# A change to a kernel

A Trainium2 kernel in Tile. Each change is traced through the code before it is run; then its result is given, and at the end why.

## The inputs

From the reference program:

~~~python
D_MODEL = 1024
BATCH = 1
SEQ = 512
DEPTH = 2
DEC_BATCH = 8
DEC_SEQ = 8
PAST_LEN = 4096
PAGE_SIZE = 128
N_MIXERS = 2
N_A = (DEPTH + 1) // 2
N_B = DEPTH // 2
A_WIDTH = 2 * D_MODEL
A_CONV = 3
B_WIDTH = 2 * D_MODEL
B_CONV = 4
B_HEADS = 4
B_DK = B_WIDTH // B_HEADS
B_DV = B_WIDTH // B_HEADS
B_CHUNK = 64
RMS_EPS = 1e-6
LN_EPS = 1e-5
kernel_name = "hybrid_shortconv_mlstm_step"
_drawn_inputs = setup_inputs
def setup_inputs(seed: int = 0) -> dict:
    key = jax.random.key(seed)
    ks = jax.random.split(key, 24)
    f32 = jnp.float32
    def nrm(k, shape, scale):
        return jax.random.normal(k, shape, f32) * scale
    ig_bias = nrm(ks[19], (N_B, B_HEADS), 0.1)
    fg_bias = jnp.linspace(3.0, 6.0, B_HEADS, dtype=f32)[None, :] + nrm(ks[20], (N_B, B_HEADS), 0.01)
    return {
        'x_prompt': nrm(ks[0], (BATCH, SEQ, D_MODEL), 1.0),
        'x_sample': nrm(ks[1], (DEC_BATCH, DEC_SEQ, D_MODEL), 1.0),
        'state_conv_a': nrm(ks[2], (N_A, DEC_BATCH, A_CONV - 1, A_WIDTH), 1.0),
        'state_conv_b': nrm(ks[3], (N_B, DEC_BATCH, B_CONV - 1, B_WIDTH), 1.0),
        'state_C': nrm(ks[4], (N_B, DEC_BATCH, B_HEADS, B_DK, B_DV), B_DK ** -0.5),
        'state_n': nrm(ks[5], (N_B, DEC_BATCH, B_HEADS, B_DK), B_DK ** -0.5),
        'state_m': nrm(ks[6], (N_B, DEC_BATCH, B_HEADS), 1.0),
        'norm_w': 1.0 + nrm(ks[7], (DEPTH, D_MODEL), 0.02),
        'final_norm_w': 1.0 + nrm(ks[8], (D_MODEL,), 0.02),
        'a_w_in': nrm(ks[9], (N_A, D_MODEL, 4 * A_WIDTH), D_MODEL ** -0.5),
        'a_conv_w': nrm(ks[10], (N_A, A_CONV, A_WIDTH), A_CONV ** -0.5),
        'a_w_out': nrm(ks[11], (N_A, A_WIDTH, D_MODEL), A_WIDTH ** -0.5),
        'b_w_in': nrm(ks[12], (N_B, D_MODEL, 2 * B_WIDTH), D_MODEL ** -0.5),
        'b_conv_w': nrm(ks[13], (N_B, B_CONV, B_WIDTH), B_CONV ** -0.5),
        'b_conv_b': nrm(ks[14], (N_B, B_WIDTH), 0.02),
        'b_w_q': nrm(ks[15], (N_B, B_WIDTH, B_HEADS * B_DK), B_WIDTH ** -0.5),
        'b_w_k': nrm(ks[16], (N_B, B_WIDTH, B_HEADS * B_DK), B_WIDTH ** -0.5),
        'b_w_v': nrm(ks[17], (N_B, B_WIDTH, B_HEADS * B_DV), B_WIDTH ** -0.5),
        'b_w_if': nrm(ks[18], (N_B, 3 * B_WIDTH, 2 * B_HEADS), (3 * B_WIDTH) ** -0.5),
        'b_b_if': jnp.concatenate([ig_bias, fg_bias], axis=-1),
        'b_skip': 1.0 + nrm(ks[21], (N_B, B_WIDTH), 0.02),
        'b_onorm_w': 1.0 + nrm(ks[22], (N_B, B_WIDTH), 0.02),
        'b_w_out': nrm(ks[23], (N_B, B_WIDTH, D_MODEL), B_WIDTH ** -0.5),
    }
def setup_inputs(seed=0):
    import zlib
    import numpy as np
    out = dict(_drawn_inputs(seed))
    spreads = {}
    factors = {}
    for name, (base, spread) in spreads.items():
        noise = np.random.default_rng([zlib.crc32(name.encode()), seed]).standard_normal(out[name].shape)
        drawn = base * np.exp(spread * noise) if base else spread * noise
        out[name] = __import__('jax').numpy.asarray(drawn.astype(out[name].dtype))
    for name, factor in factors.items():
        out[name] = (out[name] * factor).astype(out[name].dtype)
    return out
~~~

## The kernel

This version passes the check below. Parts that the changes do not touch are left out, as marked.

~~~python
from collections import deque
from contextlib import ExitStack, nullcontext
import numpy as np
import concourse.bass as bass
from concourse import mybir
F32 = mybir.dt.float32
F32R = mybir.dt.float32r
BF16 = mybir.dt.bfloat16
AF = mybir.ActivationFunctionType
ALU = mybir.AluOpType
PSUM = bass.MemoryType.PSUM
DRAM = bass.MemoryType.DRAM
P = 128
D = 1024
W = 2048
KD = D // P
NW = W // P
NH = 4
NP = 512
NS = 64
NT = NP + NS
# ... lines 22 to 29 left out
    COLS[_name] = _n
    _n += _cnt
NCOL = _n
CST = {}
_n = 0
for _name, _cnt in (("ident", 128), ("ones", 128), ("causal", 128), ("smask", 256), ("sel", 64),
                    ("seln", 4), ("gmask", 4), ("k_low", 1), ("v_low", 1), ("v_one", 2)):
# ... lines 37 to 43 stand in the diff
H0 = 4
H1 = 2
WARM2 = 14
LAG = 6
AHEAD = 2
FH = 2
SECOND = tuple(range(3, 14, 2))
# ... lines 51 to 56 left out
def trunk(tc, io):
    nc = tc.nc
    ctx = ExitStack()
    with ctx:
        act = ctx.enter_context(tc.tile_pool(name="act", bufs=N_SLOT))
        wpool = ctx.enter_context(tc.tile_pool(name="wpool", bufs=2))
        const = ctx.enter_context(tc.tile_pool(name="const", bufs=1))
        small = ctx.enter_context(tc.tile_pool(name="small", bufs=2))
        accs = [None, None]
        bank_tag = ["b1"]
        def accumulators(name, blocks=None):
            for i in (1,) if blocks is None else (1, 0):
                if accs[i] is not None:
                    accs[i][0].close()
                    accs[i] = None
            for i in (0, 1) if blocks else (1,):
                stack = ctx.enter_context(ExitStack())
                accs[i] = stack, stack.enter_context(tc.tile_pool(name=f"{name}{i}", bufs=4, space=PSUM))
        loads = {}
        def load_buffers(tag, name, bufs=None):
            for t in ("C", "raw") if tag == "raw" else ("C",):
                if t in loads:
                    loads.pop(t)[0].close()
            stack = ctx.enter_context(ExitStack())
            loads[tag] = stack, stack.enter_context(tc.tile_pool(name=name, bufs=1)), bufs
        def load_tile(name, tag):
            uid[0] += 1
            return loads[tag][1].tile([P, 2, 512], F32, name=f"{name}{uid[0]}", tag=tag, bufs=loads[tag][2])
        dram = ctx.enter_context(tc.tile_pool(name="dram", bufs=1, space=DRAM))
        uid = [0]
        layer0 = [False]
        def X(n=NT, name="x"):
            if not layer0[0]:
                return T(n, name=name)
            uid[0] += 1
            return loads["C"][1].tile([P, n], F32, name=f"{name}{uid[0]}", tag="X", bufs=7)
        def T(n=NT, dt=F32, name="t"):
            uid[0] += 1
            SLOTS[f"{name}{uid[0]}"] = n
            return act.tile([P, n], dt, name=f"{name}{uid[0]}", tag="T")
        def R(n=NT, name="r"):
            return T(n, F32R, name)
        def mm(name="mm"):
            uid[0] += 1
            return accs[1][1].tile([P, 1024], F32, name=f"{name}{uid[0]}", tag="mm", bufs=2)
        def block(name="blk"):
            uid[0] += 1
            return accs[0][1].tile([P, 512], F32, name=f"{name}{uid[0]}", tag="blk", bufs=4)[:, 0:HT]
        def bank(name="b"):
            uid[0] += 1
            return accs[bank_tag[0] == "b1"][1].tile([P, 512], F32, name=f"{name}{uid[0]}", tag=bank_tag[0], bufs=4)
        def S(shape, dt=F32, name="s", bufs=2):
            uid[0] += 1
            return small.tile(shape, dt, name=f"{name}{uid[0]}", tag=name, bufs=bufs)
        def flat(acc, n=NT):
            return acc[:, 256:256 + n]
        load = nc.sync.dma_start
# ... lines 114 to 120 left out
        def c(name, a=0, b=None):
            o, n = CST[name]
            return cst[:, o + a:o + (n if b is None else b)]
        last_hi, last_act = [], [None]
        def split(src, scale=None, n=NT):
            hi, lo = R(n, "hi"), R(n, "lo")
            if scale is None:
                nc.scalar.copy(hi, src)
                nc.vector.tensor_tensor(lo, src, hi.bitcast(F32), ALU.subtract)
            else:
                last_hi[:] = [nc.scalar.activation(hi, src, AF.Copy, scale=scale).ins]
                nc.vector.scalar_tensor_tensor(lo, src, scale, hi.bitcast(F32), ALU.mult, ALU.subtract)
            return hi, lo
        latest = [None]
        def later_load(**kw):
            with tc.issue_after(latest[0]):
                load(**kw)
        work = deque()
        def run(n=1):
            for _ in range(min(n, len(work))):
                work.popleft()()
# ... lines 142 to 147 left out
        def tick(us):
            if clock[1] is not None:
# ... lines 150 to 155 left out
        def weight_tile():
            return load_tile("wr", "raw").rearrange("p a (k x) -> p (a k) x", x=P)
        def split_weights(raw, i, keep=False):
            if keep:
                hi, lo = [R(512, n).rearrange("p (k x) -> p k x", x=P) for n in ("kh", "kl")]
            else:
                uid[0] += 1
                hi = wpool.tile([P, 4, P], F32R, name=f"wh{uid[0]}", tag="hi", bufs=4)
                lo = wpool.tile([P, 4, P], F32R, name=f"wl{uid[0]}", tag="lo", bufs=4)
            last_act[0] = nc.scalar.copy(hi, raw[:, 4 * i:4 * i + 4, :]).ins
            nc.vector.tensor_tensor(lo, raw[:, 4 * i:4 * i + 4, :], hi.bitcast(F32), ALU.subtract)
            return hi, lo
        def raw_weights(chunk):
            raw = weight_tile()
            latest[0] = load(out=raw, in_=io["wts"][chunk]).ins
            return raw
        def weights(chunk, keep=False, raw=None):
            if raw is None:
                raw = raw_weights(chunk)
            return [split_weights(raw, i, keep) for i in range(2)]
        def step(acc, w, xs, k, first, last, parts=HALVES):
            hi, lo = w[k // 4]
            xh, xl = xs[k]
            for p, (a, x) in enumerate(((hi, xh), (hi, xl), (lo, xh))):
# ... lines 180 to 182 left out
        def products(acc, w, xs, first, last, pops=(), parts=HALVES, hook=None):
            fence = nullcontext
            for k in range(8):
                if hook and hook[0] == k:
                    ins = hook[1]()
                    fence = lambda: tc.issue_after(ins)
                with fence():
                    step(acc, w, xs, k, first, last, parts)
                if k in pops:
                    run()
                tick(0.735 if len(parts) == 2 else 0.36)
        def gemm(chunk0, nchunk, xs, pops=()):
            acc = mm("acc")
            for c_ in range(nchunk):
                products(acc, weights(chunk0 + c_), xs[8 * c_:8 * c_ + 8], c_ == 0, c_ == nchunk - 1, pops)
# ... lines 198 to 205 stand in the diff
        def mixed(xa, xb):
            a, b = T(name="fa"), T(name="fb")
            nc.vector.tensor_tensor(a[:, 0:HT], xa[:, 0:HT], xa[:, HT:NT], ALU.subtract)
            nc.vector.tensor_tensor(a[:, HT:NT], xb[:, HT:NT], a[:, 0:HT], ALU.add)
            nc.vector.tensor_tensor(b[:, 0:HT], xa[:, HT:NT], xb[:, HT:NT], ALU.subtract)
            nc.vector.tensor_tensor(b[:, HT:NT], xb[:, 0:HT], a[:, HT:NT], ALU.subtract)
            return split(a), split(b)
        def blocks_of(a, b, b11, xb):
            (ah, al), (bh, bl), (xh, xl) = a, b, xb
            f, g = slice(0, HT), slice(HT, NT)
            return {"t1": (ah[:, f], al[:, f]), "t2": (ah[:, g], al[:, g]), "t3": (bh[:, f], bl[:, f]),
                    "t4": (bh[:, g], bl[:, g]), "b11": b11, "b21": (xh[:, f], xl[:, f]), "b22": (xh[:, g], xl[:, g])}
        def forms(xa, xb):
            a, b = mixed(xa, xb)
            o = R(name="hl")
            nc.scalar.copy(o[:, 0:HT], xa[:, 0:HT])
# ... lines 222 to 277 stand in the diff
                tt(p, p, m5, ALU.subtract)
                tt(o22, o22, p, ALU.add)
                tt(o12, o12, u, ALU.subtract)
                tt(o12, o12, bw, ALU.add)
                tt(o11, o11, bx, ALU.add)
                tt(o21, o21, by, ALU.add)
                return
            if xs is None:
                tt(o22, p, m5, ALU.subtract)
                nc.scalar.copy(o11, bx)
# ... lines 288 to 301 stand in the diff
            tt(o22, o22 if mid else bv, m5, ALU.subtract)
            for go in mid[3:]:
                go()
# ... lines 305 to 332 stand in the diff
            else:
                q = T(name="sq")
                nc.scalar.activation(q, x, AF.Square)
                eng.tensor_tensor(ssq, ssq, q, ALU.add)
        last_diag, last_sum = [], []
        def rms_columns(ssq, b, fast=False):
            n = ssq[0].shape[1] // b
            sums = bank("sums")[0:b, 0:n]
            for j, t in enumerate(ssq):
                for i in range(n):
                    last_sum[:] = [nc.tensor.matmul(sums[:, i:i + 1], t[:, b * i:b * i + b], c("ones", 0, 1), start=(i + j == 0),
                                                    stop=(i == n - 1 and j == len(ssq) - 1), skip_group_check=True).ins]
            m = S([P, 4], name="ms")[0:b, 0:n]
            nc.vector.tensor_scalar(m, sums, 1.0 / D, 1e-6, ALU.mult, ALU.add)
            r = S([P, 4], name="rs")[0:b, 0:n]
            if fast:
                nc.scalar.activation(r, sums, AF.Abs_reciprocal_sqrt, bias=col("eps")[0:b, :], scale=1.0 / D)
                t = S([P, 4], name="ts")[0:b, 0:n]
                nc.vector.scalar_tensor_tensor(t, r, -0.5, m, ALU.mult, ALU.mult)
                nc.vector.tensor_tensor(t, t, r, ALU.mult)
                nc.vector.scalar_tensor_tensor(r, t, 1.5, r, ALU.add, ALU.mult)
# ... lines 354 to 356 left out
        def rms_spread(r):
            b, n = r.shape
            diag = T(b * n, name="diag")[0:b, :].rearrange("p (i t) -> p i t", t=b)
            acc = bank("rms")[:, 0:b * n]
            for i in range(n):
                last_diag[:] = [nc.vector.tensor_scalar(diag[:, i, :], ident[0:b, 0:b], r[:, i:i + 1], None, ALU.mult).ins]
                last_sum[:] = [nc.tensor.matmul(acc[:, b * i:b * i + b], c("ones")[0:b, :], diag[:, i, :],
                                                start=True, stop=True).ins]
            return acc
        def conv_steps(cv, u, ext, taps):
            n = len(taps)
            h = n - 1
            cs = cv[:, NP:NT].rearrange("p (b t) -> p b t", t=8)
            def first():
                nc.scalar.activation(cv, u, AF.Copy, scale=taps[h])
                nc.vector.tensor_copy(ext[:, :, h:h + 8], u[:, NP:NT].rearrange("p (b t) -> p b t", t=8))
            def tap(s):
                nc.vector.scalar_tensor_tensor(cv[:, s:NP], u[:, 0:NP - s], taps[h - s], cv[:, s:NP],
                                               ALU.mult, ALU.add)
                nc.vector.scalar_tensor_tensor(cs, ext[:, :, h - s:h - s + 8], taps[h - s], cs, ALU.mult, ALU.add)
# ... lines 377 to 380 left out
        load(out=cols, in_=io["cols"])
# ... lines 382 to 385 left out
        def warm_up(n):
            b = bank("warm")
            for _ in range(n):
                ins = nc.tensor.matmul(b[:, 0:256], warm[:, 0:128], warm, start=True, stop=True).ins
            return ins
        accumulators("acc0", False)
        load_buffers("raw", "raw0", 4)
        load_buffers("C", "scratch0")
        layer0[0] = True
        warm_up(WARM)
        nc.scalar.preload_act_table_set("silu_and_others")
        xs, h1, w01 = [], [], [[], []]
        raw01 = [weight_tile() for _ in range(2)]
        for k in range(KD):
            x = T(name="x")
            latest[0] = load(out=x, in_=io["xT"][k]).ins
            xs.append(x)
            if k in (0, 3):
                for c_ in range(2):
                    i = 4 * (k // 3)
                    latest[0] = load(out=raw01[c_][:, i:i + 4, :], in_=io["wts"][c_][:, i:i + 4, :]).ins
        acc01 = [mm("acc") for _ in range(2)]
        for k in range(KD):
            h1.append(split(xs[k], col("norm0", k)))
# ... lines 410 to 428 left out
        fs = []
        def first_blocks(j):
            for x, i in ((xs[2 * j], 2 * j), (xs[2 * j + 1], 2 * j + 1)):
                nc.vector.tensor_scalar(x, x, col("norm0", i), None, ALU.mult)
            b11 = [x[:, 0:HT] for x in h1[2 * j]]
            fs.append(blocks_of(*mixed(xs[2 * j], xs[2 * j + 1]), b11, h1[2 * j + 1]))
        raw_product(acc01[0])
        with tc.issue_after(raw_product(acc01[1])):
            w3 = weights(3)
            for k in range(NSQ, KD):
                sumsq(ssq, xs[k], False)
# ... lines 440 to 444 left out
        for i in range(2):
            nc.scalar.copy(rb[:, 288 * i:288 * i + 288], rms_spread(rc[i]))
# ... lines 447 to 453 left out
        for f in range(NW):
            if f % 4 == 0:
                ext = T(320, name="ext")
                load(out=ext, in_=io["exa"][f // 4])
            ext_f = ext[:, 80 * (f % 4):80 * (f % 4) + 80].rearrange("p (b t) -> p b t", t=10)
            u, cv = T(name="u"), T(name="cv")
            def gated(u=u, c_=cx[0], x=cx[1]):
                nc.vector.tensor_tensor(c_, c_, rb2, ALU.mult)
                nc.vector.tensor_tensor(u, x, c_, ALU.mult)
# ... lines 463 to 465 left out
            work.append(gated)
            work.extend(conv_steps(cv, u, ext_f, [col("ca0", f), col("ca1", f), col("ca2", f)]))
            work.append(saved)
            second = f in SECOND
            if second:
                block_weights(4 * f + 2, 4 * f + 3)
            zb = [raw_weights(4 * f + i) for i in (2, 3)] if f and not second else None
            if f + 1 < NW:
                cx = [T(name="cx") if f < 11 else X(name="cx") for _ in range(2)]
            if f == 0:
                for i in range(2):
                    acc = mm("acc")
                    products(acc, weights(4 + i), h1, True, True)
                    nc.scalar.copy(cx[i], flat(acc))
                    if i:
                        block_weights(8, 9)
# ... lines 482 to 484 left out
                mark(h1[0][0][:, 0:P], h1[0][0][:, 0:HT])
            elif f + 1 < NW:
                block_pair(4 * f + 4, 4 * f + 5, fs, None, *cx, False, pops=1)
            run(len(work))
            if 0 < f < NW - 2:
                block_weights(4 * f + 8, 4 * f + 9)
            def product(i):
                if f == 0:
                    return raws[i]
                acc = mm("acc")
                products(acc, weights(4 * f + i, raw=zb[i - 2]), h1, True, True)
                return flat(acc)
            z = T(name="z")
            if second:
                b_ = T(name="b")
                block_pair(4 * f + 2, 4 * f + 3, fs, None, z, b_, False)
                za = z
            else:
                za = product(2)
            nc.vector.tensor_tensor(z, za, rb, ALU.mult)
            nc.scalar.activation(z, z, AF.Silu)
            nc.vector.tensor_tensor(cv, b_ if second else product(3), cv, ALU.mult)
            nc.vector.tensor_tensor(cv, cv, z, ALU.mult)
            ya.append(split(cv))
            if f % 4 == 3:
                store(out=io["exa_out"][f // 4], in_=ext)
        load_buffers("C", "states1", 4)
        layer0[0] = False
        store(out=io["cpa_out"], in_=cpa)
        x1s = dram.tile([KD, P, NT], F32, name="x1s")
        ssq = T(name="ssq")
        h2 = []
        for m in range(KD):
            acc = gemm(64 + 2 * m, 2, ya)
            x = T(name="x")
            load(out=x, in_=io["xT"][m])
            nc.vector.tensor_tensor(x, flat(acc), x, ALU.add)
            store(out=x1s[m], in_=x)
            h2.append(split(x, col("norm1", m)))
            sumsq(ssq, x, m == 0)
        cpb = const.tile([P, NW, 3], F32, name="cpb")
        xcs = dram.tile([NW, P, NT], F32, name="xcs")
        xm, fm, us = [], [], []
        raws = []
        for f in range(2):
            acc = gemm(80 + f, 1, h2)
            raws.append(T(name="xm"))
            nc.scalar.copy(raws[f], flat(acc))
# ... lines 533 to 535 left out
        for i in range(2):
            nc.scalar.copy(rb[:, 288 * i:288 * i + 288], rms_spread(rc[i]))
        for f in range(NW):
            if f % 4 == 0:
                ext = T(352, name="ext")
                load(out=ext, in_=io["exb"][f // 4])
# ... lines 542 to 545 left out
            else:
# ... lines 547 to 550 left out
                else:
                    nc.scalar.copy(u, flat(acc))
                    nc.vector.tensor_tensor(u, u, rb, ALU.mult)
            us.append(u)
            if f >= 8:
                xm.append(split(u))
# ... lines 557 to 559 left out
            def begin(f=f, u=u, ext_f=ext_f, cv=cv):
                cv.append(T(name="xc"))
                cv.extend(conv_steps(cv[0], u, ext_f, [col(f"cb{j}", f) for j in range(4)]))
                cv[1]()
            def end(f=f, u=u, ext=ext, cv=cv):
# ... lines 565 to 567 left out
                if f % 4 == 3:
                    store(out=io["exb_out"][f // 4], in_=ext)
                if f == NW - 1:
                    store(out=io["cpb_out"], in_=cpb)
            slow.extend([begin] + [lambda s=s, cv=cv: cv[s]() for s in (2, 3, 4)] + [end])
            if f >= LAG:
                for _ in range(5):
                    drip()
            if f == NW - 3:
                block_weights(96, 98)
        gacc = T(name="gacc")
        def gates(group, tiles):
            w = S([P, P], name="wif")
            later_load(out=w, in_=io["wif"][group])
            for a, b, _ in HALVES:
# ... lines 583 to 586 left out
                if (a, group) == (0, 0) or (b, group) == (NT, 0):
                    nc.vector.tensor_copy(gacc[:, a:b], g[:, 0:b - a])
                else:
                    nc.vector.tensor_tensor(gacc[:, a:b], g[:, 0:b - a], gacc[:, a:b], ALU.add)
# ... lines 591 to 607 left out
        vps = [dram.tile([P, 4, 512], F32, name=f"vps{h}") for h in range(NH)]
        kps = [dram.tile([4, P, 512], F32, name=f"kps{h}") for h in range(NH)]
        vss = [dram.tile([P, 2, 512], F32, name=f"vss{h}") for h in range(NH)]
        kss = [dram.tile([P, 2, 512], F32, name=f"kss{h}") for h in range(NH)]
        xc, fc = [], []
        accumulators("acc1")
        bank_tag[0] = "b1"
        mark(xm[0][0][:, 0:P], xm[0][0][:, 0:HT])
        def later_tile(f):
            x = T(name="x")
            later_load(out=x, in_=xcs[f])
            return x
        def mixed_blocks(j):
            fc.append(forms(later_tile(2 * j), later_tile(2 * j + 1)))
        for h in range(NH):
            vt = []
            for dt in (0, 2):
                f = 4 * h + dt
                pair = [T(name="v") for _ in range(2)]
                gemm_pair(96 + 2 * f, 98 + 2 * f, fm, xm, *pair, mid=[lambda j=j: mixed_blocks(j) for j in range(4)] if f == NW - 2 else None,
                          then=(100 + 2 * f, 102 + 2 * f) if f < NW - 2 else (176, 178))
                for i, v in enumerate(pair):
                    vt.append(v)
                    dup = T(256, name="dup")
# ... lines 632 to 643 stand in the diff
                st["qn"] = S([P, P], name="qn", bufs=3)
                nc.gpsimd.memset(st["qn"], 0.0)
            t = S([P, 64], name="qm")
            v = [a.rearrange("p (u g t) -> p u g t", u=2, t=8) for a in (q[:, NP:NT], t)]
            o = st["qn"].rearrange("p (g x) -> p g x", x=32)
            nc.gpsimd.tensor_tensor(v[1], v[0], nst[:, st["h"], :, dt, :].unsqueeze(3).broadcast_to([P, 2, 4, 8]), ALU.mult)
            for u in range(2):
                d = o[:, :, 8 * u:8 * u + 8]
                if dt:
                    nc.gpsimd.tensor_tensor(d, d, v[1][:, u], ALU.add)
                else:
                    nc.gpsimd.tensor_copy(d, v[1][:, u])
        later_load(out=nst.rearrange("p h u d g -> p (h u d g)"), in_=io["nst"])
        def unit(h, u, dt):
            uid[0] += 1
            halves = []
            for i in range(2):
                t = load_tile("c", "C")
                later_load(out=t, in_=io["cs"][(h * 2 + u) * 4 + dt][:, 2 * i:2 * i + 2])
                halves.append(t)
            return halves
        def query_state(st, ct, i):
# ... lines 666 to 672 left out
            if i == 7:
                pn = bank("qn")
                nc.tensor.matmul(pn[:, 0:1], st["qn"], c("ones", 0, 1), start=True, stop=True)
                qc = T(513, name="qc")
                nc.scalar.copy(qc[:, 0:512], st["q"])
                nc.vector.tensor_copy(qc[:, 512:513], pn[:, 0:1])
                qcs[st["h"]] = qc
        def scores(st, dt):
            if dt == 0:
                st["s"] = [bank("s") for _ in range(3)]
            sb = st["s"]
            kh, kl = split(st["kt"][dt][:, 0:NP], n=NP)
            qh, ql = split(st["qt"][dt][:, 0:NP], n=NP)
            for p, (a, b) in enumerate(((kh, qh), (kh, ql), (kl, qh))):
# ... lines 687 to 690 left out
                nc.tensor.matmul(sb[1][:, 384:512], a[:, 384:512], b[:, 384:512], start=False, stop=ends["stop"],
                                 skip_group_check=True)
        def sample_scores(st, u):
            sb = st["s"]
            for dt in range(4):
                nc.tensor.matmul(sb[2][:, 256 + 128 * u:384 + 128 * u],
                                 st["kd"][dt // 2][:, 256 * (dt % 2) + 128 * u:256 * (dt % 2) + 128 * u + 128],
                                 st["qp"][dt // 2][:, dt % 2, 128 * u:128 * u + 128], start=(dt == 0), stop=(dt == 3))
            if u == 1:
                ss = [T(512, name="S") for _ in range(3)]
# ... lines 701 to 708 stand in the diff
        def second_norm(ms):
            for m in ms:
                nc.vector.scalar_tensor_tensor(xs[m], xs[m], col("norm1", m), rb, ALU.mult, ALU.mult)
                h2.append(split(xs[m]))
        h2 = []
        heads = [dict(h=h, kt=[], qt=[], kd=[], qp=[]) for h in range(NH)]
        order = [4 * h + dt for h in (3, 0, 1, 2) for dt in range(4)]
        for h in (3, 0, 1, 2):
            st = heads[h]
            for dt in range(4):
                f = 4 * h + dt
                k, q = T(name="k"), T(name="q")
                def next_stage():
                    for m in range(KD):
                        x = T(name="x")
                        load(out=x, in_=x1s[m])
                        xs.append(x)
                    run(len(work))
# ... lines 727 to 735 stand in the diff
                dup = st["kd"][-1][:, 256 * (dt % 2):256 * (dt % 2) + 256]
                spread(k, dup)
                work.append(lambda k=k, dup=dup, h=h, dt=dt: by_token(
                    k, dup, KSCALE, kps[h][dt].rearrange("p (i d) -> p i d", d=128),
                    kss[h][:, :, 128 * dt:128 * dt + 128]))
                last_q = last_act[0]
# ... lines 742 to 751 left out
            work.append(lambda h=h, t=st["kt"]: gates(4 + h, t))
            work.append(lambda h=h, t=st["qt"]: gates(8 + h, t))
            if h == 2:
                break
            work.extend(lambda st=st, dt=dt: scores(st, dt) for dt in range(4))
            work.extend(lambda st=st, u=u: sample_scores(st, u) for u in range(2))
            if h in (3, 0, 1):
                work.extend(lambda h=h, i=i: query_state(heads[h], unit(h, *divmod(i, 4)), i) for i in range(8))
        accumulators("acc2", False)
        load_buffers("raw", "raw2", 2)
        load_buffers("C", "states2", 6)
        zs = {h: [] for h in range(NH)}
        def z_tile(pops=()):
            f = sum(len(x) for x in zs.values())
            acc = gemm(192 + f, 1, h2, pops)
# ... lines 767 to 769 left out
            else:
                nc.scalar.copy(z, flat(acc))
            zs[f // 4].append(z)
        table, last_silu, raw_z = [], [], []
        def silu(out, src):
            with tc.issue_after(table[0]):
                last_silu[:] = [nc.scalar.activation(out, src, AF.Silu).ins]
        def silu_table():
            with tc.issue_after(last_exp[0].ins):
                table.append(nc.scalar.preload_act_table_set("silu_and_others").ins)
            raw_z.extend(t for h in range(NH) for t in zs[h])
        keep = T(name="keep")
        load(out=keep[0:16, :], in_=io["keep"])
# ... lines 783 to 787 left out
        rows = [T(name=n)[0:16, :] for n in ("ig", "fg", "t1", "lf")] + [R(name="Rs")[0:16, :] for _ in range(2)]
        rows += [R(128, name="Rp")[0:16, :] for _ in range(2)] + [T(512, name="bun"), T(384, name="bs"), T(256, name="sm")[0:16, :]]
# ... lines 790 to 792 left out
        for t in rows[4:8]:
            nc.scalar.activation(t, keep[0:16, 0:t.shape[1]], AF.Copy, scale=0.0)
        def gate_rows():
            ig, fg, t1, lf, Rh, Rl, bh, bl, bun, bs, sm = rows
            B, M, Rr = fg, t1, lf
            for a, b, _ in HALVES:
                g = bank("gs")
                nc.tensor.matmul(g[0:64, 0:b - a], c("sel"), gacc[:, a:b], start=True, stop=True)
                nc.vector.tensor_scalar(fg[:, a:b], g[32:48, 0:b - a], g16[:, 1:2], None, ALU.add)
                nc.vector.tensor_scalar(ig[:, a:b], g[0:16, 0:b - a], g16[:, 0:1], None, ALU.add)
            nc.vector.scalar_tensor_tensor(t1, fg, -1.0, fg, ALU.mult, ALU.max)
            nc.scalar.activation(t1, t1, AF.Exp, scale=-1.0)
            nc.vector.tensor_scalar(lf, t1, 1.0, None, ALU.add)
            nc.vector.scalar_tensor_tensor(t1, lf, 1.0, t1, ALU.subtract, ALU.subtract)
            nc.scalar.activation(lf, lf, AF.Ln)
            nc.vector.tensor_tensor(t1, lf, t1, ALU.subtract)
            nc.vector.scalar_tensor_tensor(lf, fg, 0.0, t1, ALU.min, ALU.subtract)
            nc.vector.tensor_tensor_scan(B, keep[0:16, :], lf, 0.0, ALU.mult, ALU.add)
            nc.vector.tensor_tensor_scan(M[:, 0:NP], lf[:, 0:NP], ig[:, 0:NP], 0.0, ALU.add, ALU.max)
            for b in range(8):
                s = slice(NP + 8 * b, NP + 8 * b + 8)
                nc.vector.tensor_tensor_scan(M[:, s], lf[:, s], ig[:, s], g16[:, 2 + b:3 + b], ALU.add, ALU.max)
# ... lines 815 to 894 left out
        def stack(src, scale, lows, out):
            hi = R(512, "sth")[:, 0:src.shape[1]]
# ... lines 897 to 901 left out
        def fetch(name, *srcs, n=512):
            fetched[name] = []
            for src in srcs:
                t = T(n, name="ld")
                load(out=t, in_=src)
                fetched[name].append(t)
# ... lines 908 to 937 left out
        behind = []
# ... lines 939 to 946 left out
        def store_half(after=None):
            while behind:
                n, t = behind.pop(0)
                h, u, dt = units[n // 2]
                ins = store(out=io["cs_out"][(h * 2 + u) * 4 + dt][:, 2 * (n % 2):2 * (n % 2) + 2], in_=t).ins
                if after is not None:
                    tc.add_manual_dep(ins, after.name, mybir.DependencyInfo(mybir.DependencyClass.NoSync,
                                                                            mybir.DependencyReason.DATA))
        def piece(n):
# ... lines 956 to 976 left out
            for j in range(2):
                r = bank("r")
                nc.tensor.matmul(r, kst[2 * i + j][:, 128 * dt:128 * dt + 128], vst[:, 0:512], start=True, stop=True)
                ins = nc.vector.scalar_tensor_tensor(ct[:, j, :], ct[:, j, :], dec[:, o + j:o + j + 1], r,
# ... lines 981 to 1009 left out
        def weighted_keys(h, dt):
            t, = fetched.pop(("k", h, dt))
            hi, lo = R(512, "hi"), R(512, "lo")
# ... lines 1013 to 1036 left out
        def sample_numerators(h):
# ... lines 1038 to 1047 left out
            nc.vector.tensor_tensor(qc, flat(acc, 513), qc, ALU.add)
            st["nums"].append(qc)
        def head_norm(h):
            nums = heads[h]["nums"]
            mv = S([P, 5, 2], name="mv")
            ln = S([P, 6, 5], name="ln")
            md, rq, vv, sc, em, tt = [ln[:, i, :] for i in range(6)]
            for i in range(5):
                st6 = S([P, 6], name="st6")
# ... lines 1057 to 1065 left out
            nc.vector.tensor_scalar(vv, vv, 1e-5, None, ALU.add)
            nc.gpsimd.tensor_tensor(sc, vv, half_[:, 0:5], ALU.pow)
            nc.vector.tensor_tensor(sc, sc, rq, ALU.mult)
            nc.vector.scalar_tensor_tensor(tt, mv[:, :, 0], -1.0, sc, ALU.mult, ALU.mult)
            for i in range(5):
                if i % 2:
                    nc.scalar.activation(nums[i][:, 0:512], nums[i][:, 0:512], AF.Identity, bias=tt[:, i:i + 1],
# ... lines 1073 to 1077 left out
        def head_out(h, et):
# ... lines 1079 to 1082 left out
            if et == 0:
# ... lines 1084 to 1086 left out
                for i in range(4):
                    y2[f + i] = T(name="y2")
                    nc.scalar.activation(
                        y2[f + i][:, NP:NT].rearrange("p (u g t) -> p u g t", u=2, t=8),
# ... lines 1091 to 1097 left out
            x, = fetched.pop(("x", f))
            z = zs[h][et]
            nc.vector.scalar_tensor_tensor(o, x, col("skip", f), o, ALU.mult, ALU.add)
            nc.vector.tensor_tensor(o, o, z, ALU.mult)
            y2[f] = o
        def split_out(f):
            y2[f] = split(y2[f])
        def final_state(h, dt):
# ... lines 1106 to 1111 left out
            nc.scalar.copy(t, flat(acc, 514))
            store_act(out=io["cp_out"][4 * h + dt], in_=t)
        def fetch_keys(h, dt):
            fetch(("k", h, dt), kps[h][dt])
        x2 = []
        def fetch_x(m):
            fetch(("x1", m), x1s[m], n=NT)
        def first_half(m, pops=()):
            if m + 1 < KD:
                fetch_x(m + 1)
            x, = fetched.pop(("x1", m))
            acc = mm("acc")
            products(acc, weights(208 + 2 * m), y2[0:8], True, True, pops)
            nc.vector.tensor_tensor(x, flat(acc), x, ALU.add)
            x2.append(x)
# ... lines 1127 to 1132 stand in the diff
        fetch(("ks", 2, 0), kss[2][:, 0, :])
        load_half(0)
        load_half(1)
        gate_rows()
        st = heads[2]
        work.extend(lambda dt=dt: scores(st, dt) for dt in range(4))
        work.extend(lambda u=u: sample_scores(st, u) for u in range(2))
# ... lines 1140 to 1143 left out
        work.append(gate_columns)
        z_tile((4,))
        clock[:] = EARLY, EARLY
        for jt in range(4):
            prep_values(0, jt)
        for dt in range(2):
            fetch_keys(0, dt)
        def decays(h):
# ... lines 1152 to 1157 stand in the diff
        for h in range(NH):
            for it in range(4):
                numerators(h, it)
                run(h == 3)
            if h == 3:
                for m in range(FH, FH + FI):
                    first_half(m)
            for dt in range(2):
# ... lines 1166 to 1172 stand in the diff
            if h < 3 and "vst" not in heads[h + 1] and ("vs", h + 1) not in fetched:
                fetch_stack(h + 1)
            if h == 0:
                decays(2)
                z_tile((1, 3, 5))
            for dt in range(4):
# ... lines 1179 to 1186 left out
            for f in range(4 * h, 4 * h + 4):
                fetch(("x", f), xcs[f], n=NT)
# ... lines 1189 to 1196 left out
            else:
                preps(h + 1)
                if h == 2:
                    work.extend(lambda f=f: split_out(f) for f in range(4, 8))
# ... lines 1201 to 1209 left out
            work.extend(lambda h=h, et=et: head_out(h, et) for et in range(4))
            z_tile((0, 1, 2, 3, 4, 5, 6, 7))
            if h == 2:
                work.append(lambda: "vst" in heads[3] or value_stack(3))
                work.extend(lambda f=f: split_out(f) for f in range(8, 12))
# ... lines 1215 to 1217 left out
        run(len(work))
        for m in range(FH + FI, 4):
            first_half(m)
        work.extend(lambda et=et: head_out(3, et) for et in range(4))
        work.extend(lambda f=f: split_out(f) for f in range(12, 16))
        for m in range(4, KD):
            first_half(m, (0, 3, 6))
        run(len(work))
        with tc.issue_after(last_silu[0]):
            nc.scalar.preload_act_table_set("abs_reciprocal_sqrt_and_small")
        cuts = [slice(0, 320), slice(320, NT)]
        ssq = T(name="ssq")
        sq = [None, None]
        def second_half(m, w, parts, hook=None):
# ... lines 1232 to 1234 left out
            for i in parts:
                x = x2[m][:, cuts[i]]
                n = x.shape[1]
                nc.vector.tensor_tensor(x, acc[:, 512 * i:512 * i + n], x, ALU.add)
                sq[i] = ssq[:, cuts[i]] if m == 0 else T(n, name="sq")
                nc.scalar.activation(sq[i], x, AF.Square)
                if 0 < m < KD - 1:
                    nc.vector.tensor_tensor(ssq[:, cuts[i]], ssq[:, cuts[i]], sq[i], ALU.add)
# ... lines 1243 to 1318 left out
def _arrays(a):
# ... lines 1320 to 1325 left out
    wts = np.concatenate([t.reshape(-1, P, KD, P) for t in (
# ... lines 1327 to 1368 left out
def _results(r):
# ... lines 1370 to 1372 left out
    C = r["cs_out"].reshape(4, 2, 4, P, 4, 512).transpose(1, 4, 0, 2, 3, 5).reshape(8, NH, 512, 512)
# ... lines 1374 to 1399 left out
~~~

## The check

Each version is built for the chip and then run in the instruction-level simulator with its race detector on. The run must end, and the outputs must be finite and agree with the reference within bounds. A version can fail by a data race, a semaphore race, a deadlock, NaN or inf, wrong values, a read of memory that it has not written, or a refusal by the build. The simulator fills memory that was never written with NaN and refuses most reads of bytes that still belong to an earlier tile. Tile gives a tile its slot at its first write; tiles of one tag take their slots in the order in which the code first writes them, while other ready work may be reordered; a deadlock over slots is found when the kernel is built. The race detector takes semaphore waits and drains, with what follows from them, as order. Queue order serves between TensorE's matmuls and transposes, except in the row-tile case below; on another engine it does not order a compute instruction's write after an earlier compute instruction's read, whatever the distance. It also counts as data races, when nothing orders them, two engines on one PSUM bank and 32-partition quadrant, reads included; two matmuls from different row tiles of one tiling mode into one bank and quadrant; and two Pool instructions in which different Q7 cores both read or both write the same 16 partitions, the cores being counted from each operand's start partition. A wait on an engine's compute instruction covers its earlier compute instructions. Most reads of SBUF or PSUM bytes last written under another tensor's name are refused, padding included.

## Change 1, to the kernel above

~~~diff
--- before.py
+++ after.py
@@ -37,7 +37,7 @@
     CST[_name] = (_n, _cnt)
     _n += _cnt
 NCST = _n
-N_SLOT = 72
+N_SLOT = 70
 HT = NT // 2
 PACE = 3.45
 NSQ = 4
@@ -198,8 +198,9 @@
             return acc
         def parts_of(src):
             uid[0] += 1
-            hi = wpool.tile([P, 4, P], F32R, name=f"wh{uid[0]}", tag="hi", bufs=4)
-            lo = wpool.tile([P, 4, P], F32R, name=f"wl{uid[0]}", tag="lo", bufs=4)
+            n = src.shape[1]
+            hi, lo = [wpool.tile([P, n, P], F32R, name=f"w{t[0]}{uid[0]}", tag=t if n == 4 else t[0] + "x",
+                                 bufs=4 if n == 4 else 2) for t in ("hi", "lo")]
             last_act[0] = nc.scalar.copy(hi, src).ins
             nc.vector.tensor_tensor(lo, src, hi.bitcast(F32), ALU.subtract)
             return hi, lo
@@ -222,56 +223,73 @@
             nc.vector.tensor_tensor(o[:, HT:NT], xa[:, 0:HT], o[:, 0:HT].bitcast(F32), ALU.subtract)
             return blocks_of(a, b, (o[:, 0:HT], o[:, HT:NT]), split(xb))
         ahead_of = {}
-        def block_weights(c1, c2):
-            r1, r2 = weight_tile(), weight_tile()
-            for r, c_ in ((r1, c1), (r2, c2)):
-                latest[0] = load(out=r, in_=io["wts"][c_]).ins
-            a11, a12, a21, a22 = [r[:, i:8:2, :] for r in (r1, r2) for i in range(2)]
-            s1, s2 = [X(512, name="ws").rearrange("p (k x) -> p k x", x=P) for _ in range(2)]
+        def block_sums(r1, r2, n):
+            a11, a12, a21, a22 = [r[:, i:n:2, :] for r in (r1, r2) for i in range(2)]
+            s1, s2 = ([X(512, name="ws").rearrange("p (k x) -> p k x", x=P) for _ in range(2)] if n == 8 else
+                      X(512, name="ws").rearrange("p (s k x) -> s p k x", s=2, x=P))
             nc.vector.tensor_tensor(s1, a21, a22, ALU.add)
             nc.vector.tensor_tensor(s2, s1, a11, ALU.add)
-            ahead_of[c1, c2] = a11, a12, a21, a22, s1, s2
-        def block_pair(c1, c2, fs, xs, out1, out2, add, mid=None, then=None, pops=0):
-            a11, a12, a21, a22, s1, s2 = ahead_of.pop((c1, c2))
+            return a11, a12, a21, a22, s1, s2
+        def block_weights(c1, c2, six=False):
+            groups, behind = [], []
+            for i in range(1 + six):
+                r1, r2 = weight_tile(), weight_tile()
+                for r, c_ in ((r1, c1 + i), (r2, c2 + i)):
+                    latest[0] = load(out=r, in_=io["wts"][c_]).ins
+                groups.append(block_sums(r1, r2, (8, 4)[i]))
+                behind = [r1, r2] if i else []
+            ahead_of[c1, c2] = groups, behind
+        def block_pair(c1, c2, fs, xs, out1, out2, add, mid=None, then=None, pops=0, groups=None,
+                       behind=()):
+            if groups is None:
+                groups, behind = ahead_of.pop((c1, c2))
+            a11, a12, a21, a22, s1, s2 = range(6)
+            fs = [fs[0:4], fs[4:6]]
             o11, o12, o21, o22 = out1[:, 0:HT], out1[:, HT:NT], out2[:, 0:HT], out2[:, HT:NT]
             pu = X(name="pu")
             p, u = pu[:, 0:HT], pu[:, HT:NT]
             tt = nc.vector.tensor_tensor
-            def product(bank_, w, form, start):
-                for j in range(4):
-                    hi, lo = fs[j][form]
-                    for i, (a, x) in enumerate(((w[0], hi), (w[0], lo), (w[1], hi))):
-                        nc.tensor.matmul(bank_, a[:, j, :], x, start=(start and j == 0 and i == 0), stop=(j == 3 and i == 2),
-                                         skip_group_check=True)
+            def product(bank_, block_, form, start):
+                ws = [parts_of(g[block_]) for g in groups]
+                for n, (w, g) in enumerate(zip(ws, fs)):
+                    for j, forms_ in enumerate(g):
+                        hi, lo = forms_[form]
+                        for i, (a, x) in enumerate(((w[0], hi), (w[0], lo), (w[1], hi))):
+                            nc.tensor.matmul(bank_, a[:, j, :], x, start=(start and n + j + i == 0),
+                                             stop=(n == len(groups) - 1 and j == len(g) - 1 and i == 2), skip_group_check=True)
+            def add_up(out, block_):
+                for g in groups:
+                    tt(g[out], g[out], g[block_], ALU.add)
             bx = block("p1")
-            product(bx, parts_of(a11), "b11", True)
+            product(bx, a11, "b11", True)
             by = block("p6")
             nc.scalar.activation(by, bx, AF.Copy, scale=-1.0)
             run(pops)
             bw = block("p5")
-            product(bw, parts_of(s1), "t1", True)
+            product(bw, s1, "t1", True)
             m5 = X(HT, name="m5")
             nc.scalar.copy(m5, bw)
             run(pops)
-            product(by, parts_of(s2), "t2", False)
+            product(by, s2, "t2", False)
             nc.scalar.copy(u, by)
-            tt(s2, s2, a12, ALU.add)
-            product(bx, parts_of(a12), "b21", False)
-            tt(a21, a21, a11, ALU.add)
+            add_up(s2, a12)
+            product(bx, a12, "b21", False)
+            add_up(a21, a11)
             run(pops)
-            product(by, parts_of(a21), "t3", False)
+            product(by, a21, "t3", False)
             if xs is None or add:
                 nc.scalar.copy(p, by)
             else:
                 bv = block("p7")
                 nc.scalar.copy(bv, by)
-            product(bw, parts_of(s2), "b22", False)
+            product(bw, s2, "b22", False)
             run(pops)
-            product(by, parts_of(a22), "t4", False)
+            product(by, a22, "t4", False)
             run(pops)
             mid = list(mid or ())
             for go in mid[0:2]:
                 go()
+            wx = [parts_of(r[:, 4:8, :]) for r in behind]
             if then:
                 block_weights(*then)
             if add:
@@ -288,14 +306,14 @@
                 tt(o12, bw, u, ALU.subtract)
                 nc.scalar.copy(o21, by)
                 return
-            plain(bx, bw, c1 + 1, xs, None)
+            plain(bx, bw, c1 + 1, xs, None, wx[0:1])
             nc.scalar.copy(o11, bx)
             if mid:
                 nc.scalar.copy(o12, bw)
             tt(o12, o12 if mid else bw, u, ALU.subtract)
             for go in mid[2:3]:
                 go()
-            plain(by, bv, c2 + 1, xs, None)
+            plain(by, bv, c2 + 1, xs, None, wx[1:2])
             nc.scalar.copy(o21, by)
             if mid:
                 nc.scalar.copy(o22, bv)
@@ -305,28 +323,32 @@
         def mark(w, x):
             for b in [block("mark") for _ in range(4)]:
                 nc.tensor.matmul(b, w, x, start=True, stop=True)
-        def plain(ba, bb, chunk, xs, start):
-            w = weights(chunk)
-            for k in range(8):
+        def plain(ba, bb, chunk, xs, start, w=()):
+            w = w or weights(chunk)
+            n = 4 * len(w)
+            for k in range(n):
                 (hi, lo), (xh, xl) = w[k // 4], xs[k]
                 for i, (a, x) in enumerate(((hi, xh), (hi, xl), (lo, xh))):
                     for b, t in ((ba, 0), (bb, HT)):
-                        new = start if t == 0 or start is None else True
-                        nc.tensor.matmul(b, a[:, k % 4, :], x[:, t:t + HT], start=bool(new) and k == 0 and i == 0,
-                                         stop=(k == 7 and i == 2), skip_group_check=True)
+                        nc.tensor.matmul(b, a[:, k % 4, :], x[:, t:t + HT], start=bool(start) and k == 0 and i == 0,
+                                         stop=(k == n - 1 and i == 2), skip_group_check=True)
                 if k % 2:
                     run()
                     drip()
-        def gemm_pair(c1, c2, fs, xs, out1, out2, plain_first=False, mid=None, then=None):
+        def gemm_pair(c1, c2, fs, xs, out1, out2, mid=None, then=None):
             if (c1, c2) not in ahead_of:
                 block_weights(c1, c2)
-            if plain_first:
-                for c_, o in ((c1, out1), (c2, out2)):
-                    ba, bb = block(), block()
-                    plain(ba, bb, c_ + 1, xs, True)
-                    nc.scalar.copy(o[:, 0:HT], ba)
-                    nc.scalar.copy(o[:, HT:NT], bb)
-            block_pair(c1, c2, fs, xs, out1, out2, plain_first, mid, then)
+            block_pair(c1, c2, fs, xs, out1, out2, False, mid, then)
+        def gemm_first(c1, c2, fs, xs, out1, out2, mid, then):
+            groups, _ = ahead_of.pop((c1, c2))
+            behind = [raw_weights(c_ + 1) for c_ in (c1, c2)]
+            for r, c_, o in zip(behind, (c1, c2), (out1, out2)):
+                ba, bb = block(), block()
+                plain(ba, bb, c_ + 1, xs, True, [parts_of(r[:, 4:8, :])])
+                nc.scalar.copy(o[:, 0:HT], ba)
+                nc.scalar.copy(o[:, HT:NT], bb)
+            block_pair(c1, c2, fs, None, out1, out2, True, mid, groups=groups[:1])
+            block_pair(c1, c2, fs[4:6], None, out1, out2, True, then=then, groups=[block_sums(*behind, 4)])
         def sumsq(ssq, x, first, eng=nc.vector):
             if first:
                 nc.scalar.activation(ssq, x, AF.Square)
@@ -632,12 +654,13 @@
                     spread(v, dup)
                     s = slice(128 * (dt + i), 128 * (dt + i) + 128)
                     work.append(lambda v=v, dup=dup, h=h, s=s: by_token(v, dup, 1.0, vps[h][:, :, s], vss[h][:, :, s]))
-                if 4 <= f < 12:
-                    work.extend(lambda f=8 + f - 4 + i: xc.append(split(later_tile(f))) for i in range(2))
+                if f in (8, 10):
+                    work.extend(lambda f=f + 4 + i: xc.append(split(later_tile(f))) for i in range(2))
             work.append(lambda h=h, vt=vt: gates(h, vt))
         assert not slow
         Sc, qcs = {}, {}
-        far = [dram.tile([P, 512], F32, name=f"far{i}") for i in range(3)]
+        FAR = (3, 0, 1)
+        far = {h: [dram.tile([P, 512], F32, name=f"far{h}{i}") for i in range(3)] for h in FAR}
         nst = const.tile([P, NH, 2, 4, 4], F32, name="nst")
         def query_norm(st, dt, q):
             if dt == 0:
@@ -701,8 +724,8 @@
                 nc.scalar.activation(ss[0], sb[0], AF.Copy, scale=KSCALE)
                 nc.vector.tensor_scalar(ss[1], sb[1], KSCALE, None, ALU.mult)
                 nc.scalar.activation(ss[2], sb[2], AF.Copy, scale=KSCALE)
-                if st["h"] == 3:
-                    for t, d in zip(ss, far):
+                if st["h"] in far:
+                    for t, d in zip(ss, far[st["h"]]):
                         store(out=d, in_=t)
                 else:
                     Sc[st["h"]] = ss
@@ -727,9 +750,11 @@
                     second_norm(range(KD))
                 if (h, dt) == (2, 3):
                     xs = []
-                gemm_pair(128 + 4 * f, 130 + 4 * f, fc, xc, k, q, plain_first=(h, dt) == (3, 0),
-                          mid=[next_stage] if (h, dt) == (2, 3) else None,
-                          then=next(((128 + 4 * g, 130 + 4 * g) for i, g in enumerate(order) if i and order[i - 1] == f), None))
+                then = next(((128 + 4 * g, 130 + 4 * g, True) for i, g in enumerate(order) if i and order[i - 1] == f), None)
+                if (h, dt) == (3, 0):
+                    gemm_first(128 + 4 * f, 130 + 4 * f, fc, xc, k, q, [lambda j=j: mixed_blocks(j) for j in (4, 5)], then)
+                else:
+                    gemm_pair(128 + 4 * f, 130 + 4 * f, fc, xc, k, q, mid=[next_stage] if (h, dt) == (2, 3) else None, then=then)
                 st["kt"].append(k)
                 if dt % 2 == 0:
                     st["kd"].append(T(512, name="kd"))
@@ -1127,6 +1152,8 @@
         with tc.issue_after(last_q):
             nc.scalar.preload_act_table_set("natural_log_exp_and_others")
         run(len(work))
+        if 0 in far:
+            fetch(("S", 0), *far[0])
         fetch_values(0)
         fetch_stack(0)
         fetch_stack(2)
@@ -1152,6 +1179,8 @@
             work.extend(lambda t=t: decay_scores(h, t) for t in range(3))
         decays(0)
         z_tile((1, 3, 5))
+        if 1 in far:
+            fetch(("S", 1), *far[1])
         decays(1)
         work.extend(lambda t=t: prep_scores(0, t) for t in range(4))
         z_tile((0, 1, 2, 3, 4, 5, 6))
@@ -1166,7 +1195,7 @@
                 weighted_keys(h, dt)
                 fetch_keys(h, dt + 2)
             if h == 0:
-                fetch(("S", 3), *far)
+                fetch(("S", 3), *far[3])
             if h in (0, 3):
                 sample_numerators(h)
                 head_norm(h)
~~~

### Trace

**Step 1, the hunks.**
- `N_SLOT` 72 → 70: slots of tag T in `act`.
- `parts_of`: tiles of width `n`; `n == 4` keeps tags `hi`/`lo` with 4 buffers, otherwise `hx`/`lx` with 2.
- `block_sums`, `block_weights(six)`, `block_pair(groups, behind)`: a second group of two blocks; four `raw` tiles; one more X tile.
- `plain`: takes ready weights, `n = 4 * len(w)`.
- `gemm_first`: replaces `plain_first`.
- `xc` is filled only for `f in (8, 10)`; `fc` gets entries 4 and 5.
- `far`: three DRAM tiles for each of heads 3, 0, 1; fetches of `("S", 0)` and `("S", 1)`.

**Step 2, space.** Two T slots fewer free 2 × 576 × 4 = 4608 B. `hx` and `lx` cost 2 tags × 2 buffers × 2 × 128 × 4 = 4096 B. SBUF use does not grow.

**Step 3, indices.** Do the twelve blocked inputs and the four plain ones tile the contraction? Group 0 is chunk c1, k 0..7, with `fs[0:4]`, inputs 0..7. Group 1 is chunk c1+1, k 0..3, with `fs[4:6]`, inputs 8..11. `plain` gets `r[:, 4:8, :]` and `xs[0..3]`. `f=f + 4 + i` with f = 8, 10 yields inputs 12, 13, 14, 15. The sum is complete.

In `gemm_first`, does `fs[4:6]` exist? It is evaluated at the second `block_pair` call, after the first has run `mid[0:2]`, which appends j = 4 and 5. Both calls use `add` onto outputs first written by the plain copies. No term is missing.

**Step 4, start and stop flags.** `start and n + j + i == 0` holds once in each call with `True`, that is once in `bx` and once in `bw`. `stop` holds at the last group, last j, i = 2. With one group of two (the second call) the stop is at j = 1. `product(..., False)` accumulates on columns already written. `plain(bx, bw, ..., None)` starts nothing, so it adds. `gemm_first` uses `True` with two fresh blocks, one start in each. Flags agree.

**Step 5, raw tiles.** `load_buffers("raw", "raw0", 4)` gives 4, and the next printed raw pool is `raw2`. A six-wide `block_weights` writes four. It runs under `if then:`, after `product(by, a22, ...)` and after `wx = [parts_of(...)]`, so all four earlier tiles have had their last reads in code order. In `gemm_first`, two from 176/178 and two from `raw_weights` again make four. Tag `hi` holds the last product's tile and two of `wx`, within 4. The raw tiles cannot jam.

**Step 6, the unpacking.** `s1, s2 = X(512).rearrange("p (s k x) -> s p k x", ...)` needs the access pattern to iterate over its first dimension. Whether it does is library behaviour that no printed line shows. Each half, once indexed, is `[p, k, x]` with dim 0 the partitions, which is legal for VectorE. This remains a small risk.

**Step 7, how quickly `work` drains.** In `plain`, `if k % 2: run()` previously ran over k = 0..7: four pops per call, eight per pair. Now n = 4: k = 1 and 3, two per call, four per pair. `gemm_pair` passes no `pops`, so `run(pops)` pops nothing. What does a head push? Visible: one `by_token` per dt (4), two `gates`, four `scores`, two `sample_scores`, eight `query_state`: 20. Four pairs formerly popped 32; now they pop 16. The backlog grows, and keeps `kt` and `qt` live. Lines 742 to 751 are left out; they may add items or pops.

**Step 8, standing T tiles.** One `forms` entry holds `split(a)`, `split(b)`, `o` and `split(xb)`: 7 tiles. Before: 4 × 7 + 8 × 2 = 44. Now: 6 × 7 + 4 × 2 = 50. They live through the last pair. The sums ahead take 3 tiles (s1, s2 of group 0 and one packed pair) instead of 2. So the standing load rises by 7 while the pool loses 2. The `far` stores save `Sc[0]` and `Sc[1]`, 6 tiles, but only once those heads have been scored.

**Step 9, head 0, dt 0 by hand.** Pending from head 3: one `by_token`, two `gates`, four `scores`, two samples, eight states. Live before any pop: 50 inputs, 8 of `kt`/`qt`, 2 of `kd`, 1 `gacc`, `rb`, 3 sums: 65. `qp` is indexed like `kd`; if it too is of tag T, 67. `pu` and `m5` are added.

The first plain pops `by_token` and a gate, then `o11` is written into k. The second pops a gate and `scores(0)`. That allocates kh, kl, then qh, ql. With the three sums still held the count is 50 + 8 + 2 + 2 + 1 + `rb` + 3 + m5 + k = 69; kh makes 70, and kl is the 71st. It depends on `qp`, so this trip alone is marginal.

**Step 10, the later heads.** Continue the queue with 4 pops per pair. After head 0: one state and four `by_token` remain, and 16 are added, 21. Head 1, dt 0: the state and three `by_token`; dt 1: the last `by_token`, two gates, score 0. At score 0, head 0 still holds its 8 tiles and head 1 already has k and q of dt 0. After head 1: nine remain, 25 with the additions. Head 2: dt 0 and dt 1 pop states and `by_token`; dt 2 reaches score 0 of head 1.

Live there, without any `qp`: 50 + 3 sums + 7 of head 1's `kt`/`qt` + 4 of head 2's + 2 + 3 `kd` + `gacc` + `rb` + 2 `qcs` + m5 + k = 75, before all four split tiles are counted. The pool has 70.

The old schedule at the corresponding worst place, head 2 dt 0, comes to 44 + 7 + 2 + 2 + 1 + `rb` + 2 + `pu` + m5 + 4 + 2 `qcs` + 3 `Sc[0]` = 70 of 72. This count agrees with a passing version.

**Step 11, can reordering rescue it?** A tile of tag T waiting for a slot holds back every later first write of T. Among the tiles that would be freed are `kt`/`qt` (after later splits, which need new T tiles), `m5` (after the write of q, itself a later T tile) and `fc` (after the last pair). Each of these releases lies behind the blocked write. The wait then likely closes on itself, and the builder finds it.

**Step 12, the far scores.** Stores to `far[h]` and the fetches are on named DRAM tiles, written by `sample_scores` before the fetches in code order. How `decay_scores` picks between `Sc` and `fetched` is left out; head 3 already took this route.

**Step 13, weighing.** Indices, flags, raw buffers and space close. The T pool does not: standing tiles rise by 7, slots fall by 2, and halved pops hold two heads' keys and queries at once. The forecast is a slot deadlock at build. What could overturn it is an extra `run` in lines 742 to 751; the unpacking in step 6 is the lesser alternative.

Verdict before the run: it deadlocks (chance of passing: 30 in 100).

### Result

The version deadlocked.

~~~text
DeadlockException: Deadlock detected!
Tile qn1828_13969 (needed by I-13970, InstMemset from kernel.py::668) is waiting for a slot of tag 'qn' of pool 'small' (bufs=3); all of that tag's slots are held by qn1292_10078, qn1454_11317, qn1641_12638.
Tile hi1487_11558 (needed by I-11560, InstTensorCopy from kernel.py::128) is waiting for a slot of tag 'T' of pool 'act' (bufs=70); all of that tag's slots are held by gacc867_7118, hi1082_8872, hi1085_8890, hi1123_9172, hi1126_9190, hi1155_9412, hi1157_9416, hi1160_9423, hi1166_9437, hi1168_9441, hi1171_9448, hi1192_9559, hi1194_9563, hi1197_9570, hi1206_9645, hi1208_9649, hi1211_9656, hi1252_9922, hi1254_9926, hi1257_9933, hi1263_9947, hi1265_9951, hi1268_9958, hl1159_9420, hl1170_9445, hl1196_9567, hl1210_9653, hl1256_9930, hl1267_9955, k1294_10086, k1330_10381, k1368_10679, k1404_10974, kd [cut]
Tile wh1512_11735 (needed by I-11737, InstTensorCopy from kernel.py::204) is waiting for a slot of tag 'hx' of pool 'wpool' (bufs=2); all of that tag's slots are held by wh1505_11678, wh1509_11707.
Tile p11503_11673 (needed by I-11682, InstMatmult from kernel.py::258) is waiting for a slot of tag 'blk' of pool 'acc0a0' (bufs=4); all of that tag's slots are held by p11459_11328, p51463_11357, p61462_11355, p71473_11469.
Tile wh1515_11788 (needed by I-11790, InstTensorCopy from kernel.py::204) is waiting for a slot of tag 'hi' of pool 'wpool' (bufs=4); all of that tag's slots are held by wh1504_11674, wh1508_11703, wh1511_11731, wh1513_11760.
Tile wr1525_11877 (needed by I-11879, InstDMACopy from kernel.py::238) is waiting for a slot of tag 'raw' of pool 'raw0' (bufs=4); all of that tag's slots are held by wr1481_11532, wr1484_11539, wr1485_11540, wr1524_11876.
If the tiles on a line above must be live at the same time, raise bufs= for their tag or give some of them another tag.
  line 1425, in kernel: with tile.TileContext(nc, schedule_with_timeline_sim=True) as tc:
~~~

## Trying a fix

Step 7 with step 8 found it: halved pops, seven more standing tiles, two fewer slots. The jam comes earlier, at hi1487, the first score split in head 0, dt 1, with all 70 `T` slots held. The repair must score before `then` takes three sums, and regain two slots.

~~~diff
--- before.py
+++ after.py
@@ -38,5 +38,5 @@
     _n += _cnt
 NCST = _n
-N_SLOT = 70
+N_SLOT = 72
 HT = NT // 2
 PACE = 3.45
@@ -200,6 +200,5 @@
             uid[0] += 1
             n = src.shape[1]
-            hi, lo = [wpool.tile([P, n, P], F32R, name=f"w{t[0]}{uid[0]}", tag=t if n == 4 else t[0] + "x",
-                                 bufs=4 if n == 4 else 2) for t in ("hi", "lo")]
+            hi, lo = [wpool.tile([P, n, P], F32R, name=f"w{t[0]}{uid[0]}", tag=t, bufs=4) for t in ("hi", "lo")]
             last_act[0] = nc.scalar.copy(hi, src).ins
             nc.vector.tensor_tensor(lo, src, hi.bitcast(F32), ALU.subtract)
@@ -291,4 +290,6 @@
                 go()
             wx = [parts_of(r[:, 4:8, :]) for r in behind]
+            if behind:
+                run(8)
             if then:
                 block_weights(*then)
~~~

Eight pops before `block_weights(*then)` finish a head's four scores while no sums are live; with `qp` counted as T, head 2 dt 0 peaks near 70 of 72. Moving the narrow parts to `hi` and `lo` frees 4096 B, so 72 slots fit as in the passing version. The four `hi` buffers hold the last product's two and `wx`'s two. The risk is left-out T or bank use in the moved pops, or a later jam that this one hid. Chance of passing: 72 in 100.

The patched version passed the check.

The patched version passed, which confirms that tag `T` no longer jams and that `hi` and `lo` can carry the narrow parts; it was not run on a chip. The patch cures the fault, giving up the slot cut and the separate `hx`/`lx` buffers. "The repair must" is too strong: the message also allows another tag. The peak counted `qp` by a guess at left-out lines. No hunk was tested alone.

## Why change 1 failed

The deciding rule is in the check's text: tiles of one tag are first written in code order. `scores` frees a key only after both parts of its split are written. `pu` and `m5` are freed only after writes to the outputs, later tiles of that tag. Before the change, 72 slots, 44 standing inputs, two sums ahead and eight pops per pair kept a slot free for each split.

On a chip. The build stops while the instructions are being ordered, so no program exists and nothing reaches a chip.

The trace in hindsight. The forecast was right, by the right pool: steps 7, 8 and 11 decided it. The standing 50 of step 8 matches the names printed.

Step 10 looks for the jam at too late a place: "Head 2: dt 0 and dt 1 pop states and `by_token`; dt 2 reaches score 0 of head 1". The build had already stopped in head 0's second pair, likely at score 1 of head 3. Its sum of 75 adds up, but describes a moment not reached.

Step 9's doubt about `qp` stays open: whether it is of tag T rests on left-out lines, and score 0 seemingly got through. Step 6's unpacking is settled, since the patched version keeps it and passed.

To carry over. When a change cuts the slots of a tag, cuts the pops that drain deferred work or adds standing tiles, count that tag's live tiles at the first deferred items that allocate, not only in the later, fuller heads.
